# A change to a kernel

A Trainium2 kernel in raw Bass. Each change is traced through the code before it is run; then its result is given, and at the end why.

## The inputs

From the reference program:

~~~python
D_MODEL = 1024
BATCH = 1
SEQ = 512
DEPTH = 1
MEM_LEN = 256
MIX_WIDTH = D_MODEL
GDN_HEADS = 4
GDN_HEAD_DIM = 128
GDN_WIDTH = GDN_HEADS * GDN_HEAD_DIM
CFM_WIDTH = MIX_WIDTH - GDN_WIDTH
GDN_SHORT_CONV = 4
CHUNK = 64
CFM_KERNEL = 31
XATTN_HEADS = 4
XATTN_HEAD_DIM = D_MODEL // XATTN_HEADS
D_FF = 2816
FFN_CONV = 3
EPS = 1e-6
IN_COLS = 4 * GDN_WIDTH + 2 * GDN_HEADS + 2 * CFM_WIDTH
DEPTH_2 = 2
N_A_LAYERS = DEPTH_2 // 2
N_B_LAYERS = DEPTH_2 - N_A_LAYERS
RET_HEADS = 4
RET_QK_DIM = 256
RET_V_DIM = 512
RET_WIDTH = RET_HEADS * RET_V_DIM
RET_QK_WIDTH = RET_HEADS * RET_QK_DIM
RET_CHUNK = 128
ROPE_BASE = 10000.0
SB_HEADS = 8
SB_QK_DIM = 128
SB_V_DIM = 256
SB_QK_WIDTH = SB_HEADS * SB_QK_DIM
SB_WIDTH = SB_HEADS * SB_V_DIM
SB_BLOCK = 128
_drawn_inputs = setup_inputs
def setup_inputs(seed=0):
    out = dict(first_inputs(seed))
    for name, value in second_inputs(seed + 1).items():
        if name != "x":
            out[name + "_2"] = value
    return out
def setup_inputs(seed=0):
    import zlib
    import numpy as np
    out = dict(_drawn_inputs(seed))
    spreads = {}
    factors = {'cfm_ln_b': 3.114,
     'ffn_conv_b': 2.749,
     'ret_norm_post_2': 5.823,
     'kv_norm_2': 6.609,
     'sb_norm_pre_2': 6.175,
     'sb_norm_post_2': 6.991}
    for name, (base, spread) in spreads.items():
        noise = np.random.default_rng([zlib.crc32(name.encode()), seed]).standard_normal(out[name].shape)
        drawn = base * np.exp(spread * noise) if base else spread * noise
        out[name] = __import__('jax').numpy.asarray(drawn.astype(out[name].dtype))
    for name, factor in factors.items():
        out[name] = (out[name] * factor).astype(out[name].dtype)
    return out
~~~

## The kernel

This version passes the check below. Parts that the changes do not touch are left out, as marked.

~~~python
from contextlib import ExitStack
import numpy as np
import concourse.bass as bass
from concourse import mybir
F32 = mybir.dt.float32
F32R = mybir.dt.float32r
ALU = mybir.AluOpType
ACT = mybir.ActivationFunctionType
AXX = mybir.AxisListType.X
T = 512
NB = 4
EPS = 1e-6
# ... lines 13 to 38 left out
    def wait_ge(self, sem, value):
        if self.had.get(sem.name, 0) < value:
            self.had[sem.name] = value
            self.e.wait_ge(sem, value)
# ... lines 43 to 45 left out
    def wait_ge(self, *a, **k):
        return self
    def then_inc(self, *a, **k):
        return self
# ... lines 50 to 58 left out
class Side:
# ... lines 60 to 70 left out
    def ticks(self, n):
        for _ in range(n):
# ... lines 73 to 76 left out
def bc(ap, n):
    return ap.unsqueeze(2).broadcast_to([ap.shape[0], ap.shape[1], n])
def bm(ap, n):
    return ap.unsqueeze(1).broadcast_to([ap.shape[0], n, ap.shape[1]])
# ... lines 81 to 110 left out
def program(nc, A, out):
    root = ExitStack()
    with root:
        def sem(n):
# ... lines 115 to 120 stand in the diff
        SL = [alloc(root, f"sl{i}", [128, SLAB], F32R) for i in range(NSPL)]
        XH = alloc(root, "xh", [128, 8, T], F32R)
        XL = alloc(root, "xl", [128, 8, T], F32R)
        X2HU = alloc(root, "x2hu", [128, 4, T], F32R)
# ... lines 125 to 127 left out
        ONE = alloc(root, "one", [128, 128])
        RB = alloc(root, "rb", [128, T])
        RC = alloc(root, "rc", [128, 16])
        MSQ = alloc(root, "msq", [128, 16])
# ... lines 132 to 140 stand in the diff
        KQ = KM[:].rearrange("p (a b) m -> p a (b m)", b=2)
        VM = QK0[:].rearrange("p a t -> p (a t)").rearrange("p (b c) -> p b c", b=2)
        with ExitStack() as ph:
            XW = [alloc(ph, f"u_x{i}", [128, 1024]) for i in range(4)]
# ... lines 145 to 168 left out
        with ExitStack() as ph:
# ... lines 170 to 172 left out
            SX = alloc(ph, "sx", [128, 16])
        with ExitStack() as ph:
            UP = [alloc(ph, f"up{i}", [128, T + 4]) for i in range(4)]
            UC = [alloc(ph, f"uc{i}", [128, T]) for i in range(4)]
        with ExitStack() as ph:
# ... lines 178 to 191 stand in the diff
        QKS = (QK0, QK1)
        MXH = X2HU[:].rearrange("p k (a t) -> p (k a) t", a=2)
        MXL = X2LU[:].rearrange("p k (a t) -> p (k a) t", a=2)
        ABT = VF[0:8, :]
# ... lines 196 to 204 stand in the diff
        ab = SMV[:, 0:32].rearrange("p (b c) -> p b c", c=8)
        def sv(i, n=16):
            return SMV[:, 32 + i * 16:32 + i * 16 + n]
        def sv3(i):
# ... lines 209 to 211 left out
        def xt(k):
            return (QK0, ACC)[k // 4][:, k % 4, :]
# ... lines 214 to 223 left out
        RR = (slice(0, 64), slice(64, 128))
# ... lines 225 to 241 left out
        d_prm, d_cst, d_wab, d_mem, d_cm, d_ch, d_cs, d_dd, d_sb = (
# ... lines 243 to 246 left out
        hi, lo, used = sig("w_hi"), sig("w_lo"), sig("slab_done")
# ... lines 248 to 265 left out
        rtv, rta, rtm, rtg = sig("ret_vec"), sig("ret_act"), sig("ret_ps"), sig("ret_pool")
        stv, sta, stm = sig("stick_vec"), sig("stick_act"), sig("stick_ps")
        signals = [d_prm, d_cst, d_wab, d_mem, d_cm, d_ch, d_cs, d_dd, d_sb, *d_x, *d_h, *d_w, hi, lo, used, xh, xl,
                   x2h, x2l, sq, sa, cs, ms, pw, dg, rw, rb, zero, hvp, yr, cv, cva, wabh, wabl, lgt, lgp, dcv, dca, vtp, vts,
                   gmm, gdv, gac, ggp, memh, meml, memq, glv, gla, tpd, tpa, tpp, kmv, vma, gtv, gta, lnv, lna, lnp,
                   lnq, onv, onp, onq, ya, yv, hv, axm, axv, axa, ffv, ffa, rtv, rta, rtm, rtg, stv, sta, stm]
        order = weight_order()
        at = {key: j for j, key in enumerate(order)}
# ... lines 274 to 280 left out
        TH = (slice(0, 256), slice(256, 512))
# ... lines 282 to 297 left out
        RVB = ((6, 5, 0, 1), (0, 1, 2, 3), (0, 1, 2, 3), (0, 1, 2, 3))
# ... lines 299 to 303 left out
        def hsq(k):
            return ACC[:, k // 2, TH[k % 2]]
        def tensor_program(e):
            pe = Lane(e)
            bg, fg, side = Side(), Side(), Side()
            rel = [[] for _ in range(8)]
# ... lines 310 to 315 left out
            def three(dst, wh, wl, ah, al, start, stop):
                e.matmul(dst, wh, ah, start=start, stop=False, skip_group_check=True)
                e.matmul(dst, wl, ah, start=False, stop=False, skip_group_check=True)
                return e.matmul(dst, wh, al, start=False, stop=stop, skip_group_check=True)
            def one(dst, a, b, start, stop):
                return e.matmul(dst, a, b, start=start, stop=stop, skip_group_check=True)
            def beat():
                bg.tick()
                fg.tick()
                side.tick()
# ... lines 326 to 395 left out
            def bcast(key, b, n=T):
                pe.wait_ge(*dg[key])
                one(bank(b)[:, 0:n], ONE[:], DG[:, 0:n], True, True).then_inc(*rw(key))
# ... lines 399 to 596 left out
            def mem():
# ... lines 598 to 609 left out
                one(bank(3)[:, 0:256], ONE[:], DG[:, 0:256], True, True).then_inc(*rw("mem"))
# ... lines 611 to 636 left out
            def cfm_norm():
# ... lines 638 to 648 left out
                one(b[:], ONE[:], DG[:], True, True).then_inc(*lnp("mrow"))
# ... lines 650 to 662 left out
                one(b[:], ONE[:], DG[:], True, True).then_inc(*lnp("vrow"))
                rel[5] = [(lnv, ("sc", 3))]
                yield
            def gdn_out(p):
# ... lines 667 to 675 left out
                for h in range(2):
# ... lines 677 to 679 left out
                    one(b[:], ONE[:], DG[:], True, True).then_inc(*onp((p, "row", h)))
# ... lines 681 to 725 left out
            def boundary(b, j0, moving, beats):
                for hf in range(2):
                    c = TH[hf]
                    for k in range(8):
# ... lines 730 to 748 left out
                        for tb in range(2):
                            t = one(PS[4][:, 2 * hf + tb:2 * hf + tb + 1], hsq(k)[:, tb * 128:tb * 128 + 128], ONE[:, 0:1],
# ... lines 751 to 760 left out
            def attend(h):
                Q, Pm = QX[h % 2], PM[h % 2]
                for u in range(2):
# ... lines 764 to 766 left out
                    for v in range(2):
                        c = slice((2 * u + v) * 128, (2 * u + v) * 128 + 128)
# ... lines 769 to 774 left out
                for _ in range(3):
# ... lines 776 to 785 left out
                for et in range(2):
                    B = 4 + et
                    b = bank(B)
                    for mb in range(2):
                        pe.wait_ge(*axa[("pt", h, mb)])
                        pe.wait_ge(*vma[(h // 2, mb)])
                        c = slice(h * 256 + et * 128, h * 256 + et * 128 + 128)
# ... lines 793 to 816 left out
            for part, (a0, b0) in enumerate(FFN):
# ... lines 818 to 837 left out
            def retain(h):
                for s in range(NB):
# ... lines 840 to 842 left out
                    pe.wait_ge(*rtv[("rot", h, 1, 1)])
                    for d_ in range(2):
                        t = one(b[:, 0:n], KR[:, d_, s * 128:s * 128 + 128], QR[:, d_, s * 128:T], d_ == 0, d_ == 1)
                    t.then_inc(*rtm(("s", h, s)))
                    rel[B] = [(rtv, ("sc", h, s))]
                    yield
# ... lines 849 to 859 stand in the diff
                while not gated[h]:
                    yield
                yield
                for et in range(4):
                    B = 4 + et % 2
                    b = bank(B)
                    pe.wait_ge(*rtv[("g", h, 3)])
                    for tb in range(NB):
                        t = e.transpose(b[:, tb * 128:tb * 128 + 128], GR[:, tb, et * 128:et * 128 + 128], IDN[:])
# ... lines 869 to 873 left out
            for h in range(4):
                if h == 0:
                    boundary(3, j, [(X, "b3")] * 3, 2)
                for i in range(4):
                    if h:
                        slab(j + i, X, "b3", at_bank=[i])
                    rel[i] = [(rtv, ("tm", h, i))]
# ... lines 881 to 887 stand in the diff
                    rel[tb] = [(rta, ("g", h, tb))]
                gated[h] = True
                j += 12
                if h % 2:
# ... lines 892 to 901 left out
            def weights(p, h):
                ZZ = ZZS[h]
                for s in range(NB):
# ... lines 905 to 907 left out
                    pe.wait_ge(*stv[("q", p, 1)])
                    t = one(b[:, 0:n], KS[:, h, s * 128:s * 128 + 128], QS[:, h, s * 128:T], True, True)
                    t.then_inc(*stm(("z", p, h, s)))
                    rel[B] = [(stv, ("z", p, h, s))] + ([(sta, ("z", p, h, s))] if n > 128 else [])
# ... lines 912 to 914 left out
                for _ in range(4):
                    yield
                for s in range(NB):
# ... lines 918 to 928 stand in the diff
                        yield
            def values(p, h):
                ZZ = ZZS[h]
                for et in range(2):
# ... lines 933 to 936 left out
                    for s in range(NB):
                        n = (4 - s) * 128
                        pe.wait_ge(*sta[("w", p, h, s)])
                        pe.wait_ge(*(sta if p == 3 and s % 2 else stv)[("v", p, s)])
                        t = one(b[:, T - n:T], VS[:, s, h * 256 + et * 128:h * 256 + et * 128 + 128],
                                ZZ[:, SOFF[s]:SOFF[s] + n], s == 0, s == 3)
                    t.then_inc(*stm(("o", p, h, et)))
                    rel[B] = [(stv, ("o", p, h, et))]
# ... lines 945 to 958 left out
            for p in range(4):
                if p == 0:
                    boundary(4, j, [(X, "b4"), (X, "b4"), (X2, "2b4")], 2)
                for i in range(4):
# ... lines 963 to 966 left out
                    rel[i] = [(stv, ("k" if i < 2 else "q", p, i % 2))]
# ... lines 968 to 977 left out
                for part in ("gv" if p == 3 else "vg"):
                    if part == "v":
                        tokens(j, X, "b4", SVB[p])
                        for tb in range(NB):
                            rel[SVB[p][tb]] = [(sta, ("v", p, tb)) if p == 3 and tb % 2 else (stv, ("v", p, tb))]
                        flow["v"].add(p)
                    else:
                        for kk in range(4):
                            slab(j + kk, X2, "2b4", at_bank=[kk])
                            rel[kk] = [(stv, ("g", p, kk))]
# ... lines 988 to 993 left out
        def scalar_program(e):
# ... lines 995 to 997 left out
            def beat(n=1):
                for _ in range(n):
                    bg.tick()
                    fg.tick()
                    side.tick()
                    gp.tick()
            def ahead(n):
                while st["hi"] < min(n, NS):
# ... lines 1006 to 1009 left out
                    e.activation(SH[j % NSPL][:], RAW[j % NRAW][:], ACT.Copy).then_inc(*hi(j))
# ... lines 1011 to 1027 left out
            def y_rstd(b, hf):
# ... lines 1029 to 1032 left out
                e.activation(YR[:, TH[hf]], PS[7][:, TH[hf]], ACT.Ln, scale=1.0 / 1024, bias=EPB[:]).then_inc(
                    *yr((b, hf, "ln")))
                ac.wait_ge(*yr[(b, hf, "ln")])
                e.activation(YR[:, TH[hf]], YR[:, TH[hf]], ACT.Exp, scale=-0.5).then_inc(*yr((b, hf)))
# ... lines 1037 to 1041 left out
            def tile_hi(b, k, hf, g, dst, s, key, free):
                ac.wait_ge(*hv[(b, k, hf)])
                ac.wait_ge(*free)
                e.activation(dst[:, k, TH[hf]], H[:, k, TH[hf]], ACT.Copy, scale=prm(g[0], g[1] + k)).then_inc(
# ... lines 1046 to 1049 left out
            for k in range(8):
                ac.wait_ge(*d_x[k // 2][k // 2])
                e.activation(XH[:, k, :], xt(k), ACT.Copy, scale=prm("norm_g", k)).then_inc(*xh(("x", k)))
# ... lines 1053 to 1057 left out
                if k == 5:
                    ac.wait_ge(*d_wab["wab"])
                    e.activation(WABH[:], WAB, ACT.Copy).then_inc(*wabh(0))
# ... lines 1061 to 1068 left out
            def decay():
                ac.wait_ge(*dcv["cum"])
                e.activation(sv(5), sv(3), ACT.Exp).then_inc(*dca("eg"))
                ac.wait_ge(*dcv["rest"])
                e.activation(sv(7), sv(7), ACT.Exp).then_inc(*dca("ekd"))
                yield
                yield
                for p in range(2):
                    for h in range(2):
                        ac.wait_ge(*dcv[("diff", p, h)])
                        e.activation(hd(R4[p], h), PS[6 + h][:], ACT.Exp).then_inc(*dca(("ea", p, h)))
# ... lines 1080 to 1084 left out
            def relu_exp(p):
                ac.wait_ge(*dcv[("diff", p, 1)])
                e.activation(UA[p], UA[p], ACT.Relu, scale=-1.0).then_inc(*dca(("relu", p)))
                ac.wait_ge(*dca[("relu", p)])
                e.activation(UA[p], UA[p], ACT.Exp, scale=-1.0).then_inc(*dca(("dec", p)))
            def chain(p):
# ... lines 1091 to 1100 left out
                e.activation(UT[p], PS[KBANK[p][0]][:], ACT.Copy).then_inc(*gac((p, "tl", 0)))
                yield
                for n_ in range(5):
                    yield
                    if n_ < 4:
                        ac.wait_ge(*gmm[(p, "tx", n_)])
                        e.activation(UT[p], PS[KBANK[p][0]][:], ACT.Copy).then_inc(*gac((p, "tl", n_ + 1)))
                    yield
                yield
                for h in range(2):
                    ac.wait_ge(*gmm[(p, "u", h)])
                    e.activation(hd(R3[p], h), PS[KBANK[p][h]][:], ACT.Copy).then_inc(*gac((p, "u", h)))
                yield
                for par in range(2):
                    ac.wait_ge(*gmm[(p, "w", par)])
                    dst = R1[p].rearrange("p (g q c) -> p g q c", q=2, c=64)[:, :, par, :]
                    e.activation(dst, g3(PS[KBANK[p][par]][:]), ACT.Copy).then_inc(*gac((p, "w", par)))
# ... lines 1118 to 1120 left out
                for h in range(2):
                    ac.wait_ge(*gmm[(p, "o", 7)])
                    e.activation(QK[:, h, :], PS[6 + h][:], ACT.Copy).then_inc(*gac((p, "ot", h)))
            def mem():
                for k in range(8):
                    ac.wait_ge(*d_mem["mem"])
                    e.activation(MXH[:, k, :], mt(k), ACT.Copy, scale=prm("mem_g", k)).then_inc(*memh(("m", k)))
# ... lines 1128 to 1134 left out
            def taps_gp(c):
                for j in range(31):
# ... lines 1137 to 1139 left out
                    if j == 0:
                        e.activation(ACC[:, c, :], src, ACT.Identity, scale=w, bias=prm("cb", c)).then_inc(*tpa((c, 0)))
                    else:
# ... lines 1143 to 1149 left out
                        e.activation(tmps[j % 2], src, ACT.Copy, scale=w).then_inc(*tpa((c, j)))
# ... lines 1151 to 1159 left out
            e.activation(LNC[:, 12:16], PRM[:, PCOL["alog"]:PCOL["alog"] + 4], ACT.Exp).then_inc(*dca("ea"))
            e.activation(sv3(0), ab[:, :, 0:4], ACT.Abs).then_inc(*dca("abs"))
            ac.wait_ge(*dca["abs"])
            e.activation(sv(0), sv(0), ACT.Exp, scale=-1.0).then_inc(*dca("exp"))
            ac.wait_ge(*dca["exp"])
            e.activation(sv(0), sv(0), ACT.Ln, bias=1.0).then_inc(*dca("ln"))
# ... lines 1166 to 1198 left out
            def cfm_norm():
                yield
                yield
                for c in range(4):
                    ac.wait_ge(*lnv[("xc", c)])
                    ac.wait_ge(*(lnp[("var", c - 2)] if c >= 2 else onp[(0, "cs")]))
                    e.activation(SQ[c % 2][:], ACC[:, c, :], ACT.Square).then_inc(*lnq(c))
                yield
                yield
            def cfm_tail(c):
                ac.wait_ge(*lnv[("sc", c)])
                e.activation(ACC[:, c, :], ACC[:, c, :], ACT.Silu, bias=prm("lb", c)).then_inc(*lna(c))
                ac.wait_ge(*lna[c])
                ac.wait_ge(*used[39])
                e.activation(X2H[:, 4 + c, :], ACC[:, c, :], ACT.Copy).then_inc(*x2h(("2mix", 4 + c)))
# ... lines 1214 to 1220 left out
            def head_hi(k):
                ac.wait_ge(*onv[(k // 2, "fin", k % 2)])
                e.activation(X2H[:, k, :], GT[:, k, :], ACT.Copy).then_inc(*x2h(("2mix", k)))
            def mem_v(cg, j):
                for tb in range(2):
# ... lines 1226 to 1228 left out
                    e.activation(VM[:, tb, cg * 512:cg * 512 + 512], PS[2 * cg + tb][:],
                                 ACT.Copy, scale=LNC[:, 2 + tb:3 + tb]).then_inc(*vma((cg, tb)))
# ... lines 1231 to 1262 left out
            def y_first(y, b, m, j, bk, src_used=None):
# ... lines 1264 to 1266 left out
                e.activation(Y[:, m, :], PS[bk][:], ACT.Copy).then_inc(*ya((y, m)))
            def y_half(b, m, hf, j, mt=1):
                if b < 3:
# ... lines 1270 to 1272 left out
                    e.activation(Y[:, m, TH[hf]], src, ACT.Copy).then_inc(*ya((f"y{b}", m, hf)))
# ... lines 1274 to 1276 left out
            def boundary(b, j, j0, pres, beats, mt=1):
# ... lines 1278 to 1300 left out
                if j0:
# ... lines 1302 to 1304 left out
                    for _ in range(16):
# ... lines 1306 to 1313 left out
            def attend(h):
                Pm = PM[h % 2]
                for u in range(2):
# ... lines 1317 to 1319 left out
                    for v in range(2):
                        tb = 2 * u + v
                        e.activation(Pm[:, tb, :], PS[4 + u][:, v * 256:v * 256 + 256], ACT.Exp, scale=1.0 / 16,
                                     bias=SX[:, 4 + tb:5 + tb],
                                     accum_out=SX[:, 8 + tb:9 + tb]).then_inc(*axa(("e", h, tb)))
                    yield
                for _ in range(3):
                    yield
                for mb in range(2):
# ... lines 1329 to 1331 left out
                    e.activation(PT[:, mb, :], PS[4 + mb][:], ACT.Copy).then_inc(*axa(("pt", h, mb)))
                yield
                for et in range(2):
                    ac.wait_ge(*axm[("o", h, et)])
                    ac.wait_ge(*used[47])
                    e.activation(X2H[:, 2 * h + et, :], PS[4 + et][:], ACT.Copy).then_inc(*x2h(("2o", 2 * h + et)))
# ... lines 1338 to 1358 left out
            for part, (a0, b0) in enumerate(FFN):
                n = 2 * (b0 - a0)
                src = f"2f{part}"
                def up_act(i, part=part, src=src, j=j):
# ... lines 1363 to 1365 left out
                    else:
                        ac.wait_ge(*ffv[("m", part, i)])
                        ac.wait_ge(*used[j - 1])
                        e.activation(X2H[:, i // 2, :], UC[(i - 1) % 4][:], ACT.Copy).then_inc(*x2h((src, i // 2)))
# ... lines 1370 to 1388 left out
                for m in range(8 if part < 2 else 4):
                    if m >= 3:
                        beat(2)
                        ahead(min(j + m + 5, j + 8) if part == 2 else j + m + 5)
                    if part == 0:
                        y_first("y3", 0, m, j + m, m if m < 3 else m % 4)
                    elif part == 2:
# ... lines 1396 to 1402 stand in the diff
                while not gated[h]:
                    yield
                yield
                for et in range(4):
# ... lines 1407 to 1412 left out
                    e.activation(X2H[:, kk, :], PS[4 + et % 2][:], ACT.Copy).then_inc(*x2h((f"2r{h // 2}", kk)))
# ... lines 1414 to 1417 left out
            for h in range(4):
# ... lines 1419 to 1423 left out
                        beat(2)
                        ahead(j + i + 5)
                bg.drain()
# ... lines 1427 to 1438 stand in the diff
                    beat(2)
                    ahead(j + 8 + g + 5)
                for tb in range(NB):
# ... lines 1442 to 1444 left out
                    e.activation(GR[:, tb, :], PS[tb][:], ACT.Silu, scale=RC[:, tb:tb + 1]).then_inc(*rta(("g", h, tb)))
# ... lines 1446 to 1466 left out
            def weights(p, h):
                ZZ = ZZS[h]
                for s in range(NB):
                    n, o = (4 - s) * 128, SOFF[s]
                    if n > 128:
                        ac.wait_ge(*stm[("z", p, h, s)])
                        ac.wait_ge(*stv[("z", p, h, s)])
                        if p:
                            ac.wait_ge(*stm[("o", p - 1, h, 1)])
                        e.activation(ZZ[:, o + 128:o + n], PS[4 + s % 2][:, 128:n], ACT.Copy).then_inc(
                            *sta(("z", p, h, s)))
                    if s % 2:
                        yield
                flow["z"] += 1
                e.preload_act_table_set("natural_log_exp_and_others")
                ac.wait_ge(*stv[("z", p, h, 3)])
# ... lines 1483 to 1494 stand in the diff
                    ac.wait_ge(*stv[("c", p, h, s)])
                    e.activation(ZZ[:, o:o + n], ZZ[:, o:o + n], ACT.Exp).then_inc(*sta(("w", p, h, s)))
                    if s % 2:
                        yield
            def values(p, h):
                for et in range(2):
# ... lines 1501 to 1503 left out
                    ac.wait_ge(*stv[("o", p, h, et)])
                    if p:
                        ac.wait_ge(*used[at[("sout", 4 * p - 1)]])
                    e.activation(MH[:, kk, :], GS[:, kk, :], ACT.Copy).then_inc(*x2h((f"2s{p}", kk)))
                    yield
            def sout(p):
# ... lines 1510 to 1515 left out
                for n in range(4 if p < 3 else 2):
# ... lines 1517 to 1519 left out
                    for m in range(2):
                        mm = 2 * n + m
                        if p == 0:
                            y_first("y5", 0, mm, j + n, 2 * (n % 2) + m)
                        elif p == 3:
# ... lines 1525 to 1530 stand in the diff
                for i in range(4):
                    if p:
                        beat(2)
# ... lines 1534 to 1546 left out
                for part in ("gv" if p == 3 else "vg"):
                    for i in range(4):
                        beat(2)
                        ahead(j + i + (4 if p == 3 and part == "v" and i == 3 else 5))
                        if part == "g":
                            ac.wait_ge(*stv[("g", p, i)])
                            e.activation(GS[:, i, :], GS[:, i, :], ACT.Silu).then_inc(*sta(("g", p, i)))
                            flow["g"].add((p, i))
                    if part == "v":
                        if p == 3:
                            for tb in (1, 3):
                                ac.wait_ge(*used[j + 3 if tb == 3 else (j + 3, tb)])
                                ac.wait_ge(*stm[("o", p - 1, 1, 1)])
                                e.activation(VS[:, tb, :], PS[SVB[p][tb]][:], ACT.Copy,
                                             scale=RC[:, tb:tb + 1]).then_inc(*sta(("v", p, tb)))
# ... lines 1562 to 1568 left out
        def vector_program(e):
# ... lines 1570 to 1572 left out
            def beat(n=1, taps=1):
                for _ in range(n):
                    bg.tick()
                    fg.tick()
                    side.tick()
                    tp.ticks(taps)
            def low(n):
                while st["lo"] < min(n, NS):
                    j = st["lo"]
                    ve.wait_ge(*hi[j])
                    e.tensor_tensor(SL[j % NSPL][:], RAW[j % NRAW][:], SH[j % NSPL][:].bitcast(F32),
                                    ALU.subtract).then_inc(*lo(j))
# ... lines 1585 to 1590 left out
            def rstd_diag(key):
                ve.wait_ge(*pw[key])
                diag(DG[:], NB, RC[:, 0:NB]).then_inc(*dg(key))
# ... lines 1594 to 1599 left out
            for k in range(8):
                ve.wait_ge(*xh[("x", k)])
                e.scalar_tensor_tensor(XL[:, k, :], xt(k), prm("norm_g", k), XH[:, k, :].bitcast(F32), ALU.mult,
                                       ALU.subtract).then_inc(*xl(("x", k)))
                if k == 2:
                    low(4)
                if k == 5:
                    ve.wait_ge(*wabh[0])
                    e.tensor_tensor(WABL[:], WAB, WABH[:].bitcast(F32), ALU.subtract).then_inc(*wabl(0))
# ... lines 1609 to 1626 left out
            def decay():
# ... lines 1628 to 1630 left out
                e.tensor_tensor(sv(7), sv(4), sv(3), ALU.subtract).then_inc(*dcv("rest"))
# ... lines 1632 to 1648 left out
            def chain(p):
# ... lines 1650 to 1716 left out
                for n in range(8):
# ... lines 1718 to 1720 left out
                    e.tensor_tensor(VN[R, :, tb, :], U4[R, :, tb, :],
                                    A_[R, 0:256].rearrange("p (h c) -> p h c", h=2), ALU.subtract).then_inc(
# ... lines 1723 to 1733 left out
            def mem():
                for k in range(8):
                    ve.wait_ge(*memh[("m", k)])
                    e.scalar_tensor_tensor(MXL[:, k, :], mt(k), prm("mem_g", k), MXH[:, k, :].bitcast(F32), ALU.mult,
                                           ALU.subtract).then_inc(*meml(("m", k)))
# ... lines 1739 to 1749 left out
            def taps(c):
                for q in range(31):
                    w = prm("cw", c * 31 + q)
                    src = CP[:, c, 2 + q:2 + q + T]
                    if q == 0:
# ... lines 1755 to 1757 left out
                        e.tensor_scalar(ACC[:, c, :], src, w, prm("cb", c), ALU.mult, ALU.add).then_inc(*tpd((c, q)))
                    else:
                        ve.wait_ge(*tpd[(c, q - 1)])
                        e.scalar_tensor_tensor(ACC[:, c, :], src, w, ACC[:, c, :], ALU.mult, ALU.add).then_inc(
# ... lines 1762 to 1900 left out
            for c in range(4):
                ve.wait_ge(*lnp["vrow"])
                e.scalar_tensor_tensor(ACC[:, c, :], ACC[:, c, :], prm("lg", c), PS[5][:], ALU.mult,
                                       ALU.mult).then_inc(*lnv(("sc", c)))
            for k in WOUT_K:
                if k >= 4:
                    ve.wait_ge(*x2h[("2mix", k)])
                    e.tensor_tensor(X2L[:, k, :], ACC[:, k - 4, :], X2H[:, k, :].bitcast(F32), ALU.subtract).then_inc(
# ... lines 1909 to 1929 left out
            def boundary(b, j, j0, gpost, pres, beats):
# ... lines 1931 to 1935 left out
                def second(k, hf):
                    c = TH[hf]
                    ve.wait_ge(*hv[(b, k, hf)])
                    for g, hi_, lo_, s, s2, key in pres:
                        ve.wait_ge(*s[(key, k, hf)])
                        e.scalar_tensor_tensor(lo_[:, k, c], H[:, k, c], prm(g[0], g[1] + k), hi_[:, k, c].bitcast(F32),
                                               ALU.mult, ALU.subtract).then_inc(*s2((key, k, hf)))
# ... lines 1943 to 1978 left out
            def attend(h):
# ... lines 1980 to 1996 left out
                for et in range(2):
                    kk = 2 * h + et
                    ve.wait_ge(*x2h[("2o", kk)])
                    e.tensor_tensor(X2L[:, kk, :], PS[4 + et][:], X2H[:, kk, :].bitcast(F32), ALU.subtract).then_inc(
# ... lines 2001 to 2032 left out
            def late_lo():
                for part, i in late:
                    ve.wait_ge(*x2h[(f"2f{part}", i // 2)])
                    e.tensor_tensor(X2L[:, i // 2, :], UC[(i - 1) % 4][:], X2H[:, i // 2, :].bitcast(F32),
                                    ALU.subtract).then_inc(*x2l((f"2f{part}", i // 2)))
# ... lines 2038 to 2069 left out
            for part, (a0, b0) in enumerate(FFN):
# ... lines 2071 to 2103 left out
            def rot(h, q):
# ... lines 2105 to 2109 left out
                ve.wait_ge(*rtv[("tm", h, 2 * q + 1)])
                e.tensor_tensor(dst[:, 0, :], TM[0][:], cos, ALU.mult)
                e.tensor_tensor(TM[2][:], TM[1][:], sin, ALU.mult).then_inc(*rtv(("s0", h, q)))
                ve.wait_ge(*rtv[("s0", h, q)])
                e.tensor_tensor(dst[:, 0, :], dst[:, 0, :], TM[2][:], ALU.subtract).then_inc(*rtv(("rot", h, q, 0)))
                e.tensor_tensor(dst[:, 1, :], TM[0][:], sin, ALU.mult)
                ve.wait_ge(*rtv[("rot", h, q, 0)])
                e.tensor_tensor(TM[2][:], TM[1][:], cos, ALU.mult).then_inc(*rtv(("s1", h, q)))
                ve.wait_ge(*rtv[("s1", h, q)])
                e.tensor_tensor(dst[:, 1, :], dst[:, 1, :], TM[2][:], ALU.add).then_inc(*rtv(("rot", h, q, 1)))
            def rqk(h, i, j):
# ... lines 2121 to 2129 stand in the diff
                    ve.wait_ge(*rtm[("s", h, s)])
# ... lines 2131 to 2139 stand in the diff
                    e.bn_stats(BN[:, tb, 0:6], b[:]).then_inc(*rtv(("b1", h, tb)))
                    ve.wait_ge(*rtv[("b1", h, tb)])
                    e.bn_aggr(BN[:, tb, 6:8], BN[:, tb, 0:6]).then_inc(*rtv(("b2", h, tb)))
                    ve.wait_ge(*rtv[("b2", h, tb)])
# ... lines 2144 to 2149 stand in the diff
                                    ALU.mult).then_inc(*rtv(("n", h, tb)))
                while not gated[h]:
                    yield
                for tb in range(NB):
                    ve.wait_ge(*rta[("g", h, tb)])
                    ve.wait_ge(*rtv[("n", h, tb)])
                    e.tensor_tensor(GR[:, tb, :], GR[:, tb, :], SQB[tb][:], ALU.mult).then_inc(*rtv(("g", h, tb)))
                yield
                for et in range(4):
# ... lines 2159 to 2161 left out
                    e.tensor_tensor(X2L[:, kk, :], PS[4 + et % 2][:], X2H[:, kk, :].bitcast(F32),
                                    ALU.subtract).then_inc(*x2l((src, kk)))
# ... lines 2164 to 2166 left out
            for h in range(4):
# ... lines 2168 to 2172 left out
                        beat(2)
                    rqk(h, i, j)
                    low(j + i + 4)
                bg.drain()
# ... lines 2177 to 2189 stand in the diff
                    low(j + 8 + g + 4)
                    beat(2)
                gated[h] = True
                j += 12
# ... lines 2194 to 2208 left out
            def weights(p, h):
                ZZ = ZZS[h]
                for s in range(NB):
                    o = SOFF[s]
                    ve.wait_ge(*stm[("z", p, h, s)])
                    ve.wait_ge(*d_sb["low"])
                    if p:
                        ve.wait_ge(*stm[("o", p - 1, h, 1)])
                    e.tensor_tensor(ZZ[:, o:o + 128], PS[4 + s % 2][:, 0:128], BIG[:], ALU.min).then_inc(
                        *stv(("z", p, h, s)))
                    if s % 2:
                        yield
                flow["z"] += 1
# ... lines 2222 to 2233 stand in the diff
                        yield
            def values(p, h):
                for et in range(2):
                    kk = 2 * h + et
# ... lines 2238 to 2240 left out
                    ve.wait_ge(*sta[("g", p, kk)])
                    e.tensor_tensor(GS[:, kk, :], GS[:, kk, :], PS[6 + et][:], ALU.mult).then_inc(
                        *stv(("o", p, h, et)))
                    ve.wait_ge(*stv[("o", p, h, et)])
                    ve.wait_ge(*x2h[(f"2s{p}", kk)])
                    e.tensor_tensor(ML[:, kk, :], GS[:, kk, :], MH[:, kk, :].bitcast(F32), ALU.subtract).then_inc(
# ... lines 2247 to 2265 left out
            for p in range(4):
# ... lines 2267 to 2270 left out
                for i in range(4):
# ... lines 2272 to 2278 left out
                    if i < 2:
                        e.tensor_tensor(KS[:, i, :], PS[i][:], RB[:], ALU.mult).then_inc(*stv(("k", p, i)))
                    else:
                        e.scalar_tensor_tensor(QS[:, i - 2, :], PS[i][:], 128.0 ** -0.5, RB[:], ALU.mult,
                                               ALU.mult).then_inc(*stv(("q", p, i - 2)))
# ... lines 2284 to 2294 left out
                for part in ("gv" if p == 3 else "vg"):
                    if part == "v":
# ... lines 2297 to 2299 left out
                        for tb in range(NB):
                            if p < 3 or tb % 2 == 0:
# ... lines 2302 to 2304 left out
                                e.tensor_scalar(VS[:, tb, :], PS[SVB[p][tb]][:], RC[:, tb:tb + 1], None,
                                                ALU.mult).then_inc(*stv(("v", p, tb)))
# ... lines 2307 to 2310 left out
                    else:
                        for kk in range(4):
# ... lines 2313 to 2316 left out
                            e.tensor_tensor(GS[:, kk, :], PS[kk][:], RB[:], ALU.mult).then_inc(*stv(("g", p, kk)))
# ... lines 2318 to 2339 left out
        def pool_program(e):
            po = Lane(e)
            bg, fg, side, gp = Side(), Side(), Side(), Side()
            def beat(n=1):
                for _ in range(n):
                    bg.tick()
                    fg.tick()
                    side.tick()
                    gp.tick()
            def power(dst, src, n):
                return e.tensor_tensor(dst, src, NH[:, 0:n], ALU.pow)
            def rstd(key):
                po.wait_ge(*ms[key])
                power(RC[:, 0:NB], MSQ[:, 0:NB], NB).then_inc(*pw(key))
# ... lines 2354 to 2410 left out
            def taps(c):
                yield
                for q in range(1, 31):
# ... lines 2414 to 2416 left out
                    e.tensor_tensor(ACC[:, c, :], ACC[:, c, :], gpb[("tmp", c, q)], ALU.add).then_inc(*tpp((c, q)))
# ... lines 2418 to 2441 left out
            def cfm_norm():
# ... lines 2443 to 2445 left out
                power(LNC[:, 8:12], LNC[:, 4:8], 4).then_inc(*pw("ln"))
# ... lines 2447 to 2543 left out
        def _(e):
            tensor_program(e)
        @block.scalar
        def _(e):
            scalar_program(e)
        @block.vector
        def _(e):
            vector_program(e)
        @block.gpsimd
        def _(e):
            pool_program(e)
        @block.sync
        def _(e):
# ... lines 2557 to 2638 left out
~~~

## The check

Each version is built for the chip and then run in the instruction-level simulator with its race detector on. The run must end, and the outputs must be finite and agree with the reference within bounds. A version can fail by a data race, a semaphore race, a deadlock, NaN or inf, wrong values, a read of memory that it has not written, or a refusal by the build. The simulator fills memory that was never written with NaN and refuses most reads of bytes that still belong to an earlier tile.

## Change 1, to the kernel above

~~~diff
--- before.py
+++ after.py
@@ -115,6 +115,9 @@
             return root.enter_context(nc.semaphore(n))
         def alloc(stack, name, shape, dt=F32):
             return stack.enter_context(nc.sbuf_tensor(name, shape, dt))
+        def under(name, shape, dt):
+            with ExitStack() as ph:
+                return alloc(ph, name, shape, dt)
         PS = [root.enter_context(nc.psum_tensor(f"ps{i}", [128, 512], F32)) for i in range(8)]
         RAW = [alloc(root, f"raw{i}", [128, SLAB]) for i in range(NRAW)]
         SH = [alloc(root, f"sh{i}", [128, SLAB], F32R) for i in range(NSPL)]
@@ -132,9 +135,11 @@
         NH = alloc(root, "nh", [128, 16])
         PH = alloc(root, "ph", [128, 8])
         EPB = alloc(root, "epb", [128, 1])
+        SPLIT = under("split", [128, 1280], F32R)
         SQ = [alloc(root, f"sq{i}", [128, T]) for i in range(2)]
         DG = alloc(root, "dg", [128, T])
         SA = DG
+        VH = under("vh", [128, 4, T], F32R)
         QK0 = alloc(root, "qk0", [128, 4, T])
         ACC = alloc(root, "acc", [128, 4, T])
         KM = alloc(root, "km", [128, 8, 256])
@@ -178,14 +183,19 @@
             CS = alloc(ph, "cs", [128, 2, T])
             DD = alloc(ph, "dd", [128, T])
             TM = [alloc(ph, f"tm{i}", [128, T]) for i in range(3)]
+            SCL = under("scl", [128, 1280], F32R)
             SC = alloc(ph, "sc", [128, 1280])
+            VL = alloc(ph, "vl", [128, NB, T], F32R)
             BN = alloc(ph, "bn", [128, NB, 10])
-            SQB = [alloc(ph, f"sqb{i}", [128, T]) for i in range(4)]
+            SQB = TM + [alloc(ph, "sqb", [128, T])]
         with ExitStack() as ph:
             MH = alloc(ph, "mh", [128, 4, T], F32R)
             ML = alloc(ph, "ml", [128, 4, T], F32R)
             ZZS = [alloc(ph, f"zz{i}", [128, 1280]) for i in range(2)]
+            SPL = under("spl", [128, 1280], F32R)
             SP = alloc(ph, "sp", [128, 1280])
+            ONR = alloc(ph, "onr", [128, 128], F32R)
+            LWR = under("lwr", [128, 128], F32R)
             BIG = alloc(ph, "big", [128, 128])
             LOW = alloc(ph, "low", [128, 128])
         MRB = CM[:].rearrange("p a b -> p (a b)")
@@ -196,9 +206,10 @@
         G16 = DG[0:16, 0:128]
         MSQR = [CP[:, 3, 32 + 256 * i:288 + 256 * i] for i in range(2)]
         SOFF = [0, 512, 896, 1152]
+        LONG = slice(0, SOFF[3])
         QR, KR = KQ[:, 0:2, :], KQ[:, 2:4, :]
         KS, QS = KQ[:, 0:2, :], KQ[:, 2:4, :]
-        VR, GR = QK0, ACC
+        GR = ACC
         VS, GS = QK0, ACC
         TRI, BLK = CM[:, 0, :], CM[:, 1, :]
         csh = {n: CH[:, i, :] for i, n in enumerate(CSH)}
@@ -849,11 +860,11 @@
                 for tb in range(NB):
                     B = 6 + tb % 2
                     b = bank(B)
-                    pe.wait_ge(*rtv[("sc", h, 3)])
+                    pe.wait_ge(*rtv[("sl", h, 3)])
                     for s in range(tb + 1):
-                        pe.wait_ge(*(rtv[("v", h, s)] if s % 2 else rta[("v", h, s)]))
-                        o = SOFF[s] + (tb - s) * 128
-                        t = one(b[:], SC[:, o:o + 128], VR[:, s, :], s == 0, s == tb)
+                        pe.wait_ge(*rtv[("v", h, s)])
+                        c = slice(SOFF[s] + (tb - s) * 128, SOFF[s] + (tb - s) * 128 + 128)
+                        t = three(b[:], SPLIT[:, c], SCL[:, c], VH[:, s, :], VL[:, s, :], s == 0, s == tb)
                     t.then_inc(*rtm(("o", h, tb)))
                     rel[B] = [(rtv, ("n", h, tb))]
                     yield
@@ -881,7 +892,7 @@
                 bg.drain()
                 tokens(j + 4, X, "b3", RVB[h])
                 for tb in range(NB):
-                    rel[RVB[h][tb]] = [(rtv, ("v", h, tb)) if tb % 2 else (rta, ("v", h, tb))]
+                    rel[RVB[h][tb]] = [(rtv, ("v", h, tb))]
                 bg.add(retain(h))
                 tokens(j + 8, X, "b3", (0, 1, 2, 3))
                 for tb in range(NB):
@@ -918,11 +929,14 @@
                     n = (4 - s) * 128
                     B = 4 + s % 2
                     b = bank(B)
-                    pe.wait_ge(*stv[("sp", p, h)])
-                    pe.wait_ge(*d_sb["low"])
-                    for q in range(s, NB):
-                        m = (4 - q) * 128
-                        t = one(b[:, n - m:n], LOW[:] if q == s else ONE[:], SP[:, SOFF[q]:SOFF[q] + m], q == s, q == 3)
+                    pe.wait_ge(*sta["lwr"])
+                    for i, part in enumerate((SPLIT, SPL)):
+                        pe.wait_ge(*(stv[("sl", p, h)] if i else sta[("sh", p, h)]))
+                        for q in range(s, 3):
+                            m = (4 - q) * 128
+                            one(b[:, n - m:n], LWR[:] if q == s else ONR[:], part[:, SOFF[q]:SOFF[q] + m],
+                                i == 0 and q == s, False)
+                    t = one(b[:, n - 128:n], LOW[:] if s == 3 else ONE[:], SP[:, SOFF[3]:], s == 3, True)
                     t.then_inc(*stm(("c", p, h, s)))
                     rel[B] = [(stv, ("c", p, h, s))]
                     if s % 2:
@@ -1396,7 +1410,10 @@
                         y_square(3, m, Y[:, m, :], yv[("y3", 2, m)])
                 j += 8
             def retain(h):
-                for _ in range(NB):
+                for s in range(NB):
+                    c = slice(SOFF[s], SOFF[s] + (4 - s) * 128)
+                    ac.wait_ge(*rtv[("sc", h, s)])
+                    e.activation(SPLIT[:, c], SC[:, c], ACT.Copy).then_inc(*rta(("sh", h, s)))
                     yield
                 for _ in range(NB):
                     yield
@@ -1427,12 +1444,13 @@
                 for g in range(3):
                     beat(2)
                     ahead(j + 4 + g + 5)
-                for tb in (0, 2):
-                    ac.wait_ge(*used[(j + 7, tb)])
+                for tb in range(NB):
+                    ac.wait_ge(*used[j + 7 if tb == 3 else (j + 7, tb)])
                     if h:
                         ac.wait_ge(*rtm[("o", h - 1, 3)])
-                    e.activation(VR[:, tb, :], PS[RVB[h][tb]][:], ACT.Copy, scale=RC[:, tb:tb + 1]).then_inc(*rta(("v", h, tb)))
-                    beat()
+                    e.activation(VH[:, tb, :], PS[RVB[h][tb]][:], ACT.Copy, scale=RC[:, tb:tb + 1]).then_inc(*rta(("v", h, tb)))
+                    if tb % 2:
+                        beat()
                 ahead(j + 12)
                 bg.add(retain(h))
                 for g in range(3):
@@ -1483,12 +1501,16 @@
                 ac.wait_ge(*sta[("z", p, h, 2)])
                 if h or p:
                     ac.wait_ge(*stm[("c", p if h else p - 1, 0 if h else 1, 3)])
-                e.activation(SP[:], ZZ[:], ACT.Abs).then_inc(*sta(("abs", p, h)))
+                F = SP[:]
+                e.activation(F, ZZ[:], ACT.Abs).then_inc(*sta(("abs", p, h)))
                 ac.wait_ge(*sta[("abs", p, h)])
-                e.activation(SP[:], SP[:], ACT.Exp, scale=-1.0).then_inc(*sta(("exp", p, h)))
+                e.activation(F, F, ACT.Exp, scale=-1.0).then_inc(*sta(("exp", p, h)))
                 ac.wait_ge(*sta[("exp", p, h)])
-                e.activation(SP[:], SP[:], ACT.Ln, bias=1.0).then_inc(*sta(("ln", p, h)))
-                for _ in range(4):
+                e.activation(F, F, ACT.Ln, bias=1.0).then_inc(*sta(("ln", p, h)))
+                yield
+                ac.wait_ge(*stv[("sp", p, h)])
+                e.activation(SPLIT[:, LONG], SP[:, LONG], ACT.Copy).then_inc(*sta(("sh", p, h)))
+                for _ in range(3):
                     yield
                 for s in range(NB):
                     n, o = (4 - s) * 128, SOFF[s]
@@ -1525,6 +1547,9 @@
                             y_square(5, mm, Y[:, mm, :], yv[("y5", 3, mm)])
             for p in range(4):
                 if p == 0:
+                    ac.wait_ge(*d_sb["low"])
+                    e.activation(ONR[:], ONE[:], ACT.Copy)
+                    e.activation(LWR[:], LOW[:], ACT.Copy).then_inc(*sta("lwr"))
                     rg_end = used[at[("rg", 15)]]
                     boundary(4, j - 8, j, [(("kvn", 0), XH, xh, "b4", (rg_end, rg_end)),
                                            (("spre", 0), X2H, x2h, "2b4", (used[fin(j - 8, 7, 0)], used[j - 1]))], 2)
@@ -2121,9 +2146,16 @@
                 ve.wait_ge(*used[j + i])
                 if h or i >= 2:
                     ve.wait_ge(*rtv[("rot", h if i >= 2 else h - 1, 0 if i >= 2 else 1, 1)])
+                if h:
+                    ve.wait_ge(*rtv[("g", h - 1, 3)])
                 e.tensor_tensor(TM[i % 2][:], PS[i][:], RB[:], ALU.mult).then_inc(*rtv(("tm", h, i)))
                 if i % 2:
                     rot(h, i // 2)
+            def score_lo(h, s):
+                c = slice(SOFF[s], SOFF[s] + (4 - s) * 128)
+                ve.wait_ge(*rta[("sh", h, s)])
+                e.tensor_tensor(SCL[:, c], SC[:, c], SPLIT[:, c].bitcast(F32), ALU.subtract).then_inc(
+                    *rtv(("sl", h, s)))
             def retain(h):
                 for s in range(NB):
                     n = (4 - s) * 128
@@ -2131,9 +2163,12 @@
                     ve.wait_ge(*d_dd[h])
                     if h:
                         ve.wait_ge(*rtm[("o", h - 1, 3)])
-                    e.tensor_tensor(SC[:, SOFF[s]:SOFF[s] + n], PS[4 + s % 2][:, 0:n], DD[:, 0:n], ALU.mult).then_inc(
-                        *rtv(("sc", h, s)))
-                    yield
+                    e.tensor_tensor(SC[:, SOFF[s]:SOFF[s] + n], PS[4 + s % 2][:, 0:n], DD[:, 0:n],
+                                    ALU.mult).then_inc(*rtv(("sc", h, s)))
+                    if s:
+                        score_lo(h, s - 1)
+                    yield
+                score_lo(h, 3)
                 for tb in range(NB):
                     b = PS[6 + tb % 2]
                     ve.wait_ge(*rtm[("o", h, tb)])
@@ -2144,6 +2179,7 @@
                     e.tensor_scalar(BN[:, tb, 9:10], BN[:, tb, 7:8], EPS, None, ALU.add).then_inc(*rtv(("b3", h, tb)))
                     yield
                     ve.wait_ge(*rtg[(h, tb)])
+                    ve.wait_ge(*rtv[("rot", h, 1, 1)])
                     if h:
                         ve.wait_ge(*rtv[("g", h - 1, tb)])
                     e.tensor_scalar(SQB[tb][:], b[:], BN[:, tb, 6:7], BN[:, tb, 8:9], ALU.subtract,
@@ -2177,13 +2213,15 @@
                 for g in range(3):
                     beat(2)
                     low(j + 4 + g + 4)
-                for tb in (1, 3):
-                    ve.wait_ge(*used[j + 7 if tb == 3 else (j + 7, tb)])
+                for tb in range(NB):
+                    ve.wait_ge(*rta[("v", h, tb)])
                     if h:
                         ve.wait_ge(*rtm[("o", h - 1, 3)])
-                    e.tensor_scalar(VR[:, tb, :], PS[RVB[h][tb]][:], RC[:, tb:tb + 1], None, ALU.mult).then_inc(
+                    e.scalar_tensor_tensor(VL[:, tb, :], PS[RVB[h][tb]][:], RC[:, tb:tb + 1],
+                                           VH[:, tb, :].bitcast(F32), ALU.mult, ALU.subtract).then_inc(
                         *rtv(("v", h, tb)))
-                    beat()
+                    if tb % 2:
+                        beat()
                 low(j + 11)
                 bg.add(retain(h))
                 for g in range(4):
@@ -2222,12 +2260,15 @@
                 ve.wait_ge(*sta[("ln", p, h)])
                 ve.wait_ge(*stv[("z", p, h, 3)])
                 e.scalar_tensor_tensor(SP[:], ZZ[:], 0.0, SP[:], ALU.max, ALU.add).then_inc(*stv(("sp", p, h)))
-                for _ in range(4):
+                yield
+                ve.wait_ge(*sta[("sh", p, h)])
+                e.tensor_tensor(SPL[:, LONG], SP[:, LONG], SPLIT[:, LONG].bitcast(F32),
+                                ALU.subtract).then_inc(*stv(("sl", p, h)))
+                for _ in range(3):
                     yield
                 for s in range(NB):
                     n, o = (4 - s) * 128, SOFF[s]
                     ve.wait_ge(*stm[("c", p, h, s)])
-                    ve.wait_ge(*stv[("sp", p, h)])
                     e.tensor_tensor(ZZ[:, o:o + n], ZZ[:, o:o + n], PS[4 + s % 2][:, 0:n], ALU.subtract).then_inc(
                         *stv(("c", p, h, s)))
                     if s % 2:
~~~

### Trace

1. The diff, hunk by hunk.
- `under`: allocates a tensor in a stack that closes at once.
- Root: `SPLIT` [128,1280] F32R before `SQ`, `DG`; `VH` [128,4,T] F32R before `QK0`.
- Retention scope: `SCL` before `SC`; new `VL`; `SQB` becomes `TM` plus one tile.
- Stick scope: `SPL` before `SP`; new `ONR`; `LWR` before `BIG`.
- `LONG` = 0:1152; `VR` removed.
- PE `retain`: `three` on SPLIT, SCL, VH, VL into banks 6, 7; waits `rtv "sl"`, `rtv "v"`; `rel` on `rtv "v"`.
- PE `weights`: two passes over SPLIT, SPL with LWR/ONR, a last fp32 matmul on `SP[:, 1152:]`; waits `sta "lwr"`, `"sh"`, `stv "sl"`.
- ACT: SC to SPLIT; VH for four tb; SP to SPLIT; ONR and LWR copies.
- DVE: waits in `rqk` and before the `SQB` write; `score_lo` writes SCL; VL; SPL; the wait on `stv "sp"` removed.

2. What does `under` alias? SBUF is freed on exit, and the passing code already reuses space across `ph` scopes. The tensor therefore shares its start address with the next allocation. SPLIT is 1280×4 = 5120 B and covers `SQ[0]`, `SQ[1]` (2048 B each) and the first 1024 B of `DG`. VH is 8192 B and covers QK0 exactly. SCL covers SC (5120 B), SPL covers SP, and LWR covers BIG (512 B), since `BIG = alloc(...)` is the line after `LWR = under(...)`. LOW comes after BIG and is not covered.

3. Space. Retention scope: VL adds 4×512×4 = 8192 B, three SQB tiles go (6144 B), net +2048 B. Stick scope: ONR adds 512 B. The total cannot be formed from the printed lines.

4. Operands. ACT writes F32R as it does for `SH` and `XH`; DVE writes F32R with a `.bitcast(F32)` input as for `SL`. The VL instruction has one PSUM tensor input, the limit that the Trainium skill's page "PSUM — Partial Sum Buffer" sets for VectorE. `three` gets F32R on both sides, 512 output columns, one bank. In stick `weights` the F32R matmuls have m = 512, 384, 256; the 128-column piece stays fp32.

5. Retention scores, h=0. DVE writes SC block 0 (0:512), signals `("sc",0,0)`. ACT waits, copies to SPLIT, signals `("sh",0,0)`. In trip s=1, `score_lo(0,0)` waits on `"sh"` and writes SC − SPLIT in place over SC's bytes. The ACT read of SC is complete by that wait, and the DVE write of SC precedes it through the ACT chain. Block 3 is 1152:1280, done by `score_lo(h, 3)`. PE waits `("sl",h,3)`; blocks 0 to 2 were signalled earlier on the same DVE counter, and each implies its `"sh"`. For h=1 the SC write waits `rtm[("o", h - 1, 3)]`, after the PE reads of SCL and SPLIT; the ACT write of SPLIT follows through `"sc"`. Indices: tb=3, s=0 gives c = 384:512; s=3 gives 1152:1280. The chain closes.

6. SPLIT over SQ and DG in retention. Do boundary users of SQ and DG overlap? ACT's first SPLIT write waits on `"sc"`, which needs `rtm "s"`, the rotations and RB from boundary 3. The lines that use SQ and DG there, and in `y_square(4, …)`, are left out; nothing is concluded from them.

7. V split. ACT writes VH[tb] after `used` and, for h>0, `rtm[("o", h - 1, 3)]`. DVE waits `rta[("v", h, tb)]` before it reads the same bank, so the two engines never read it together. PE waits `rtv "v"`, which implies VH; the bank is released on `rtv "v"`, the later reader. VL = PS×RC − VH matches the scale in the ACT copy.

8. SQB = TM[0..2]. The write of SQB[tb] waits `("rot",h,1,1)`, the last reader of TM in head h. The next head's `TM[i % 2]` write waits `("g", h - 1, 3)`, the last reader of SQB; TM[2] in `rot` follows `"tm"`. Can that wait on the DVE's own signal come before its producer? `rqk(h, 0)` for h>0 comes after `beat(2)`, with `gated[h-1]` set. After the gate loop ends, the four `"g"` instructions are issued with no yield between them. The generator has had 4+ beats earlier, from `bg.add` through four `beat(2)` calls, 8 ticks against 8 yields, so the next tick issues them. No cycle shows.

9. Stick accumulation, s=0, n=512. Pass 0: q=0 writes 0:512 with start, q=1 writes 128:512, q=2 writes 256:512; pass 1 repeats without start; the last matmul adds 384:512 with ONE. All bits were set by the first write, so everything adds. For s=3, `range(3, 3)` is empty and the single matmul has start. `SP[:, 1152:]` lies outside LONG and keeps the fp32 value. The wait on `"sh"` implies `"sp"`. The removed DVE wait on `"sp"` is implied by `stm "c"`. The removed PE wait on `d_sb["low"]` is implied by `sta["lwr"]`. SPL is written in place after `"sh"`, and the next Abs into SP waits `stm "c"` of the previous head.

10. Who writes LWR's bytes, and who else reads them? `e.activation(LWR[:], LOW[:], ACT.Copy)` runs at p=0 after `d_sb["low"]`. By step 2 those 512 B are BIG. DVE reads BIG later in every `weights(p, h)`: `e.tensor_tensor(ZZ[:, o:o + 128], PS[...][:, 0:128], BIG[:], ALU.min)`, after `d_sb["low"]`, so BIG is a loaded constant needed through p=3. Unlike SCL and SPL, this is no in-place update: the source is LOW, and the bytes overwritten belong to a mask still in use. Is the copy ordered before the read? It precedes ACT's `boundary(4, …)`, whose `xh`/`x2h` signals feed the projections, `stv "q"`, then `stm "z"`, which DVE waits on. The write is thus ordered before the first BIG read, and no race arises. No printed line rewrites BIG afterwards, and a rewrite would destroy LWR.

11. What does that read give? The bytes were last written under the name LWR and are read under the name BIG. The simulator refuses most reads of bytes that belong to another tile, this one included, which stops the run at p=0, h=0, s=0. Steps 5 and 9 read SCL and SPL under the names that wrote them, and rewrite SC and SP before reading them again, so they escape this. If the read were let through, the `min` would clamp against LOW's values instead of the mask, and the outputs would be finite but wrong.

12. Weighing. Steps 5, 7, 8 and 9 close; step 6 and the space total rest on lines left out. The one fault shown is LWR laid over BIG, met on every schedule at the first `ALU.min` of the stick phase. The forecast is a refused read of memory holding another tile's data; wrong values rank second.

Verdict before the run: it reads memory that it has not written, or goes out of bounds (chance of passing: 7 in 100).

### Result

The version read memory that it had not written, or went out of bounds.

~~~text
RuntimeError: Attempt to read data for sbuf tensor big (id: 106) accessed memory that's potentially conflicting with
  - lwr (line 117, 
~~~

## Trying a fix

Steps 10 and 11 found this fault. The refused read is of `big`, the mask in the stick phase's `ALU.min`; the conflicting tensor is `lwr`. Line 117 belongs to `lwr`, and the message is cut after it. `LWR` needs 512 bytes that neither `BIG` nor `LOW` owns, since both stay in use.

~~~diff
--- before.py
+++ after.py
@@ -196,5 +196,5 @@
             SP = alloc(ph, "sp", [128, 1280])
             ONR = alloc(ph, "onr", [128, 128], F32R)
-            LWR = under("lwr", [128, 128], F32R)
+            LWR = alloc(ph, "lwr", [128, 128], F32R)
             BIG = alloc(ph, "big", [128, 128])
             LOW = alloc(ph, "low", [128, 128])
~~~

With its own 512 bytes, `LWR` no longer overwrites `BIG`, and `LOW` stays readable for the last fp32 matmul. The printed stick allocations grow from 33280 to 33792 bytes per partition, and the full SBUF total is not printed. The other risk is a hidden clash of `SPLIT` with left-out users of `SQ` or `DG`. `SCL` and `SPL` are already ordered and read under the right names, so a pass is likely. Chance of passing: 86 in 100.

The patched version was refused by the build.

~~~text
AssertionError: ran out of SBUF while allocating tensor low (dt.float32[128, 128]); need 512B, have 256B (base=229088, top=229344)
  line 2677, in kernel: program(nc, A, out)
  line 200, in program: LOW = alloc(ph, "low", [128, 128])
  line 117, in alloc: return stack.enter_context(nc.sbuf_tensor(name, shape, dt))
~~~

### A second try, on top of the first

The first try moved `LWR` off `BIG`, but its patch fell short on space, and the build stopped before any read. The message belongs to `low`: it needs 512 B and has 256 B, since 229344 - 229088 = 256. Line 200 is its allocation, line 117 is `alloc`. Separate storage for `LWR` took 512 B; without it `LOW` would have 768 B and leave 256 B. A repair can give `LWR` bytes whose old contents are no longer needed. `LOW` serves: the ACT copy reads it, and the only other printed read is the last matmul of `weights` at s=3. Laying `LWR` over `LOW` therefore requires that matmul to read `LWR[:].bitcast(F32)`, or the same refusal would strike `low`. `BIG` goes before `LWR`, out of its way.

~~~diff
--- before.py
+++ after.py
@@ -196,6 +196,6 @@
             SP = alloc(ph, "sp", [128, 1280])
             ONR = alloc(ph, "onr", [128, 128], F32R)
-            LWR = alloc(ph, "lwr", [128, 128], F32R)
             BIG = alloc(ph, "big", [128, 128])
+            LWR = under("lwr", [128, 128], F32R)
             LOW = alloc(ph, "low", [128, 128])
         MRB = CM[:].rearrange("p a b -> p (a b)")
@@ -937,5 +937,5 @@
                             one(b[:, n - m:n], LWR[:] if q == s else ONR[:], part[:, SOFF[q]:SOFF[q] + m],
                                 i == 0 and q == s, False)
-                    t = one(b[:, n - 128:n], LOW[:] if s == 3 else ONE[:], SP[:, SOFF[3]:], s == 3, True)
+                    t = one(b[:, n - 128:n], LWR[:].bitcast(F32) if s == 3 else ONE[:], SP[:, SOFF[3]:], s == 3, True)
                     t.then_inc(*stm(("c", p, h, s)))
                     rel[B] = [(stv, ("c", p, h, s))]
~~~

The stick scope returns to 33280 printed bytes, which was built before, with 256 B spare. `BIG` keeps its bytes, and the in-place copy from `LOW` to `LWR` has the same form as the `SCL` update. PE waits for `sta["lwr"]` before either use. The s=3 matmul stays fp32 and loses nothing if the mask holds values that F32R keeps exactly, as is likely. Left-out readers of `LOW`, `SQ` or `DG` remain the risk. Chance of passing: 85 in 100.

The patched version passed the check.

The run confirms that separating `LWR` from `BIG` cures the fault; the patched version was not run on a chip. No run tested the `bitcast` hunk alone. The first try's "neither `BIG` nor `LOW` owns" is false: `LWR` may share `LOW`'s bytes once the s=3 matmul reads `LWR`. The patch gives up `LOW`'s separate copy; that F32R keeps its values exactly is a guess at left-out lines.

## Why change 1 failed

`under` frees its tensor at once, so the tensor starts where the next allocation starts, and its size and the allocations that follow it decide whose bytes it shares. Before the change `BIG` shared its bytes with no other tensor of its own scope. The refusal of bytes last written under another name is the simulator's rule.

In the patched version the copy from `LOW` is an update in place. The move cures the fault; the rename in the s == 3 matmul only satisfies the checker, and without it `low` would likely be refused (not run). On a chip the failing code would overwrite the mask too, and `min` would clamp against `LOW`'s values, giving wrong results (not run).

The first try met a second limit: the allocations alive together, those of the root and those of the open scope, must fit in SBUF, and a tensor of its own for `LWR` did not.

The trace in hindsight. Step 10 decided it, on the aliasing set down in step 2, and step 11 named the refusal. Step 6 and the space total in step 3 rested on left-out lines, as did the tick count in step 8, where the eight yields are printed but the ticking of `Side` and the condition on the `beat(2)` before `rqk` are left out. The patched version leaves those parts of the change as they were, so in the simulator `SPLIT` over `SQ` and `DG` and the `"g"` wait raise no failure. The space fits, but by less than one more tile of 512 B, as the first try showed.

To carry over. Where a change adds tensors through a helper that frees at once, name the allocations that follow each one, as far as its bytes reach, and check that each is meant to be overwritten. Then check that every later read of those bytes uses the name that last wrote them. Before giving such a tensor its own storage, check the space that is left.
